# A change to a kernel

A Trainium2 kernel in raw Bass. Each change is traced through the code before it is run; then its result is given, and at the end why.

## The inputs

From the reference program:

~~~python
D_MODEL = 1024
BATCH = 1
SEQ = 512
DEPTH = 1
GRID_W = 64
CTX_LEN = 256
HEAD_DIM = 64
NA_WIDTH = D_MODEL // 2
NA_HEADS = NA_WIDTH // HEAD_DIM
NA_WIN_ROWS = 8
NA_WIN_COLS = 16
LRU_WIDTH = D_MODEL - NA_WIDTH
LRU_BLOCKS = 8
LRU_BLOCK = LRU_WIDTH // LRU_BLOCKS
CONV_W = 4
CONV_LEFT = (CONV_W - 1) // 2
LRU_C = 8.0
MIX_WIDTH = NA_WIDTH + LRU_WIDTH
IN_COLS = 3 * NA_WIDTH + 2 * LRU_WIDTH
SPLITS = (NA_WIDTH, 2 * NA_WIDTH, 3 * NA_WIDTH, 3 * NA_WIDTH + LRU_WIDTH)
N_EXPERTS = 16
N_GROUPS = 4
EXPERTS_PER_GROUP = N_EXPERTS // N_GROUPS
TOP_K = 2
EXPERT_FF = D_MODEL // 2
N_MOD = 6
ATTN_SCALE = HEAD_DIM ** -0.5
EPS = 1e-6
NEG_INF = -1e30
kernel_name = "hybrid_natten_rglru_groupmoe_dit"
~~~

The reference program's inputs, by name, type and shape:

~~~text
x: float32 [1, 512, 1024]
c: float32 [1, 1024]
ctx: float32 [1, 256, 1024]
c_ctx: float32 [1024]
w_mod: float32 [1, 1024, 6144]
b_mod: float32 [1, 6144]
norm_mix: float32 [1, 1024]
norm_ffn: float32 [1, 1024]
w_in: float32 [1, 1024, 2560]
w_out: float32 [1, 1024, 1024]
q_gain: float32 [1, 64]
k_gain: float32 [1, 64]
na_bias: float32 [1, 8, 15, 31]
conv_w: float32 [1, 4, 512]
conv_b: float32 [1, 512]
lru_w_r: float32 [1, 2, 8, 64, 64]
lru_b_r: float32 [1, 2, 512]
lru_w_i: float32 [1, 2, 8, 64, 64]
lru_b_i: float32 [1, 2, 512]
lru_lambda: float32 [1, 2, 512]
router_w: float32 [1024, 16]
router_b: float32 [16]
exp_w1: float32 [1, 16, 1024, 512]
exp_w3: float32 [1, 16, 1024, 512]
exp_w2: float32 [1, 16, 512, 1024]
~~~

## The kernel

This version passes the check below. Parts that the changes do not touch are left out, as marked.

~~~python
import concourse.bass as bass
from concourse import mybir
from contextlib import ExitStack
F32 = mybir.dt.float32
F32R = mybir.dt.float32r
I32 = mybir.dt.int32
U32 = mybir.dt.uint32
ALU = mybir.AluOpType
ACT = mybir.ActivationFunctionType
AX = mybir.AxisListType
P = 128
D = 1024
KD = D // P
T = 512
C = 256
NT = T // P
NC = C // P
GW = 64
GR = T // GW
# ... lines 20 to 22 left out
KW = 16
# ... lines 24 to 26 left out
NE = 16
# ... lines 28 to 31 left out
QC = P // GR
KC = 2 * KW
KCOL0 = [0, QC - KW // 2, 2 * QC - KW // 2, GW - KC]
BROW = (GR - 1) * TC + QC + KC
PAD = 64
UL = 1 + C + 3 + T + 2
UO = UL - 3
XO = C + 3
R = 32
CB = P // R
# ... lines 42 to 48 stand in the diff
C_BMOD, C_NMIX, C_NFFN, C_CW, C_CB, C_BR, C_BI, C_LAM, C_C, C_CC, C_QG, C_KG, NCOL = (
    0, 48, 56, 64, 80, 84, 92, 100, 108, 116, 124, 125, 126)
def build(nc, x, c, ctx_in, c_ctx, w_mod, b_mod, norm_mix, norm_ffn, w_in, w_out, q_gain, k_gain, na_bias,
# ... lines 52 to 60 stand in the diff
    with ctx:
        def sb(name, shape, dt=F32):
            return ctx.enter_context(nc.sbuf_tensor(name, shape, dt))
        def sem(name):
            return ctx.enter_context(nc.semaphore(name))
        def placed(name, words, shape):
            tensor = sb(name, shape)
            return tensor, nc.sbuf_base - 4 * words
        ring, ring_at = placed("ring", NSLOT * CH, [P, NSLOT, CH])
        pre, pre_at = placed("pre", 22560, [P, 22560])
        hx, hx_at = placed("hx", 6144, [P, 6144])
        mix, mix_at = placed("mix", 2 * MW * T, [P, 2 * MW, T])
        gax = sb("gax", [P, D])
# ... lines 74 to 76 left out
        ones = sb("ones", [P, P])
# ... lines 78 to 84 left out
        small = sb("small", [P, 64])
# ... lines 86 to 102 left out
        rows = pre[0:NCOL, LT0:LT0 + P]
        hxT = hx[:, :].rearrange("p (k t) -> p k t", k=KD)
        x2 = hx[:, 0:4096].rearrange("p (j d) -> p j d", j=NT)
# ... lines 106 to 108 left out
        qsq = mixf[:, 0:2 * W].rearrange("p (b t) -> p b t", b=2)
        knat = mixf[:, 2 * W:4 * W].rearrange("p (b t) -> p b t", b=2)
        mod_row = pre[:, 6144:8192]
        row_sum = small[:, 32:34]
        ffn_row = small[:, 36:60].rearrange("p (z k) -> p z k", z=3)
        hsum = sb("hsum", [P, 2, 2, H])
        ytmp = pre[:, 15872:15872 + 512]
        sq_out = pre[:, 20480:20480 + D]
# ... lines 117 to 185 stand in the diff
        csem = [sem(f"expert_chunk{i}") for i in range(11)]
        def cols(w, n0, n=512):
            return w[:, n0:n0 + n].rearrange("(k p) n -> p k n", p=P)
        wm, wi, wo = w_mod[0], w_in[0], w_out[0]
        GB = (0, 1)
        YB = (2, 7)
        XB = ((0, 1), (3, 4), (0, 1), (3, 4))
        LB = (5, 5, 5, 6)
# ... lines 194 to 214 left out
        PW = 256
# ... lines 216 to 221 left out
        NH = len(homes)
# ... lines 223 to 230 left out
        H_, Y_ = B[2], B[5]
# ... lines 232 to 245 left out
        def _(sp):
            for r0, n, src in param_rows[5:]:
                sp.dma_start(pre[r0:r0 + n, LT0:LT0 + P], src).then_inc(rows_in, 16)
            for j in range(NT):
                sp.dma_start(xs[:, j, :], x[0, P * j:P * (j + 1), :]).then_inc(xsem[j], 16)
            for j in range(NC):
                sp.dma_start(xs[:, NT + j, :], ctx_in[0, P * j:P * (j + 1), :]).then_inc(xsem[NT + j], 16)
            def pieces(n0, n1):
                for n in range(n0, n1):
                    if n < 2:
                        sp.wait_ge(mod_ps, 4)
                    else:
                        sp.wait_ge(macc, n - 1)
                    sp.dma_start(piece(n), cols(wm, 2 * D + PW * n, PW)).then_inc(psem[n % 2], 16)
            for i, (name, src, s_, free) in enumerate(stream):
                if name == "q":
                    pieces(0, 8)
                if name == "o0":
                    pieces(8, 12)
                if free:
                    sp.wait_ge(*free)
                sp.dma_start(ring[:, s_, :].rearrange("p (k n) -> p k n", k=KD), src).then_inc(wsem[s_], 16)
# ... lines 268 to 274 stand in the diff
                                         "(p k) n -> p k n", p=P)).then_inc(csem[n % NH], 16)
                else:
                    sp.dma_start(chunk2(e), exp_w2[0, ORDER[e]].rearrange("(p k) n -> p k n", p=P)).then_inc(
                        csem[n % NH], 16)
            sp.wait_ge(lru_done, MW)
            fetch(0)
            sp.wait_ge(v_ps, NT + NC)
            fetch(1)
            sp.wait_ge(macc, NP)
            fetch(2)
            sp.wait_ge(sc_max, 2 * NPAIR)
            sp.wait_ge(sc_ps, 2 * NPAIR)
            fetch(3)
            fetch(4)
# ... lines 289 to 312 stand in the diff
            link_n = [0]
            def link(ins):
                link_n[0] += 1
                ins.then_inc(pch, 1)
                pool.wait_ge(pch, link_n[0])
            link(g.memset(ident[:], 0.0))
            g.affine_select(out=ident[:], in_=ident[:], compare_op=ALU.not_equal, fill=1.0, base=0,
                            pattern=[[-1, P]], channel_multiplier=1).then_inc(ident_s, 1)
            g.memset(ones[:], 1.0).then_inc(consts_ready, 1)
            g.memset(epsc[:], EPS).then_inc(consts_ready, 1)
# ... lines 323 to 332 stand in the diff
            pool.wait_ge(gw_z, 3)
            g.dma_start(gax[0:1, :], b_mod[0:1, 2 * D:3 * D]).then_inc(misc_in, 16)
            g.dma_start(gfx[0:1, :], b_mod[0:1, 5 * D:6 * D]).then_inc(misc_in, 16)
            _, landed, val = chunk("mod3")
            pool.wait_ge(landed, val)
            for d in range(2):
                for gi, w in enumerate((lru_w_r, lru_w_i)):
                    for q in range(2):
                        g.dma_start(pre[HD * q:HD * (q + 1), 13568:15616].rearrange(
                            "p (d g m n) -> p d g m n", d=2, g=2, m=MW)[:, d, gi, :, HD * q:HD * (q + 1)],
                            w[0, d].rearrange("(m q) k n -> q k m n", q=2)[q]).then_inc(gw_in, 16)
            tz = table.rearrange("(a b) -> a b", a=1)
            link(g.memset(l_h[0:1, 0:PAD], 0.0))
            g.dma_start(tz[:, 0:PAD], l_h[0:1, 0:PAD]).then_inc(tab_in, 16)
            g.dma_start(tz[:, PAD + H * TR * TC:2 * PAD + H * TR * TC], l_h[0:1, 0:PAD]).then_inc(tab_in, 16)
            g.dma_start(l_i[0:H, 0:TR * TC], na_bias[0].rearrange("h a b -> h (a b)")).then_inc(tab_z, 16)
            pool.wait_ge(tab_z, 16)
            link(g.tensor_copy(l_q[0:H, 0:TR * TC], l_i[0:H, 0:TR * TC][:, ::-1]))
            g.dma_start(tz[:, PAD:PAD + H * TR * TC].rearrange("a (h k) -> (a h) k", h=H),
                        l_q[0:H, 0:TR * TC]).then_inc(tab_in, 16)
# ... lines 353 to 365 left out
            for v, q0 in enumerate((0, QC, GW - QC)):
# ... lines 367 to 371 left out
                for h in range(H):
                    dst = bm[:, v, h, :].rearrange("p (j r) -> p r j", r=GR)
                    if v == 0:
                        link(g.affine_select(out=dst, in_=view(h, 0, KC), compare_op=ALU.is_ge, fill=NEG,
                                             base=GR * (KW // 2) + GR - 1, pattern=[[0, GR], [GR, KC]],
                                             channel_multiplier=-1))
# ... lines 378 to 380 left out
                    elif v == 1:
                        link(g.affine_select(out=dst, in_=view(h, 0, KC), compare_op=ALU.is_ge, fill=NEG,
                                             base=GR - 1, pattern=[[0, GR], [GR, KC]], channel_multiplier=-1))
                        link(g.affine_select(out=dst, in_=dst, compare_op=ALU.is_ge, fill=NEG,
                                             base=GR * (KW - 1), pattern=[[0, GR], [-GR, KC]],
                                             channel_multiplier=1))
                    else:
                        link(g.affine_select(out=dst, in_=view(h, 0, KC), compare_op=ALU.is_ge, fill=NEG,
                                             base=GR * (KW + KW // 2 - 1), pattern=[[0, GR], [-GR, KC]],
                                             channel_multiplier=1))
                        link(g.affine_select(out=dst[:, :, 0:KW], in_=dst[:, :, 0:KW], compare_op=ALU.is_ge,
                                             fill=NEG, base=-GR * (KW // 2) + GR - 1,
                                             pattern=[[0, GR], [GR, KW]], channel_multiplier=-1))
            g.nop().then_inc(bm_ready, 1)
            pool.wait_ge(v_ev, NT + NC)
            g.dma_start(V[0:HD, 6:9, :], V[HD:P, 0:3, :]).then_inc(vodd_in, 16)
            g.dma_start(V[HD:P, 6:9, :], V[0:HD, 1:4, :]).then_inc(vodd_in, 16)
            pool.wait_ge(v_ps, NT + NC)
# ... lines 399 to 483 stand in the diff
            for r0, n, src in param_rows[:5]:
                act.dma_start(pre[r0:r0 + n, LT0:LT0 + P], src).then_inc(rows_in, 16)
            for r0, src in ((C_QG, q_gain), (C_KG, k_gain)):
                for q in range(2):
                    act.dma_start(pre[r0:r0 + 1, LT0 + HD * q:LT0 + HD * (q + 1)], src).then_inc(rows_in, 16)
            act.wait_ge(cols_ready, 1)
            a.activation(cs[:].rearrange("p k s -> p s k"),
                         col[:, C_C:C_C + 16].rearrange("p (s k) -> p s k", s=2), ACT.Silu).then_inc(cs_ready, 1)
            act.wait_ge(lam_ready, 1)
            a.activation(lam[:, 1, :], lam[:, 0, :], ACT.Exp, scale=-1.0).then_inc(lam_ready, 1)
            for j in range(NT + NC):
                act.wait_ge(xsem[j], 16)
                a.activation(hx[:, D * j:D * (j + 1)], xs[:, j, :], ACT.Square, accum_out=small[:, j:j + 1]).then_inc(ssq_ready, 1)
            act.wait_ge(ssq_ready, NT + NC)
            act.wait_ge(consts_ready, 3)
            a.activation(small[:, 8:8 + NT + NC], small[:, 0:NT + NC], ACT.Sqrt, scale=1.0 / D,
                         bias=epsc[:]).then_inc(srt_ready, 1)
            def mod_rows(n):
                act.wait_ge(mod_ps, n + 1)
                a.activation(mod_row[:, 512 * n:512 * (n + 1)], B[6][:, :], ACT.Copy).then_inc(mod_ev, 1)
# ... lines 504 to 619 left out
            def router_rows(j, h, done):
# ... lines 621 to 623 left out
                a.activation(h2T[:, j % 2, 4 * h:4 * h + 4, :].rearrange("p k t -> p (k t)"), B[XB[j][h]][:, :],
                             ACT.Copy).then_inc(done, 1)
            square2(2)
            root2(2, 3)
            act.wait_ge(o_ps, NPAIR)
            router_rows(0, 0, h2_ev)
            router_rows(1, 0, h2_ev)
            act.wait_ge(h2_ev2, 2)
# ... lines 632 to 636 left out
            act.wait_ge(logit_in, NT + 1)
            a.activation(rt[:, 0:NT * NE], rt[:, 256:256 + NT * NE], ACT.Sigmoid).then_inc(aff_ready, 1)
            for j in (2, 3):
                act.wait_ge(roots_set, j)
                a.activation(xn[:, j, :].rearrange("p (q h m) -> p h q m", q=CB, h=2),
                             x2[:, j, :].rearrange("p (h q m) -> p h q m", q=CB, h=2), ACT.Copy,
                             scale=small[:, 24 + j:25 + j]).then_inc(xn2_ready, 1)
            a.activation(esil[:, 0:1], epsc[:], ACT.Silu).then_inc(sil_warm, 1)
# ... lines 645 to 703 stand in the diff
            link_n = [0]
            def link(ins):
# ... lines 706 to 713 stand in the diff
                v.memset(uraw[:, m, :], 0.0).then_inc(vz, 1)
# ... lines 715 to 725 stand in the diff
            link(v.tensor_scalar(half_b[:], col[:, C_BR:C_BR + 16], 0.5, None, ALU.mult))
            link(v.tensor_scalar(small[:, 30:31], col[:, C_QG:C_QG + 1], HD ** -0.5, None, ALU.mult))
            link(v.tensor_scalar(lam[:, 5, :], col[:, C_LAM:C_LAM + 8], -1.0, None, ALU.mult))
            v.tensor_tensor(lam[:, 0, :], lam[:, 5, :], col[:, C_LAM:C_LAM + 8], ALU.max).then_inc(lam_ready, 1)
            dve.wait_ge(lam_ready, 2)
            link(v.tensor_scalar(lam[:, 2, :], lam[:, 1, :], 2.0, None, ALU.add))
            link(v.reciprocal(lam[:, 2, :], lam[:, 2, :]))
            link(v.tensor_tensor(lam[:, 2, :], lam[:, 2, :], lam[:, 1, :], ALU.mult))
# ... lines 734 to 742 left out
            v.tensor_scalar(lam[:, 2, :], lam[:, 1, :], -4.0, None, ALU.mult).then_inc(lam_ready, 1)
            v.tensor_scalar(lam[:, 4, :], lam[:, 1, :], 2.0, None, ALU.mult).then_inc(lam_ready, 1)
            dve.wait_ge(srt_ready, 1)
# ... lines 746 to 753 left out
            for half in range(2):
                dve.wait_ge(rows2_ps, half + 1)
                part, aa = mod1[:, 8 * half:8 * half + 8, :], a1[:, 4 * half:4 * half + 4, :]
# ... lines 757 to 767 left out
            def mod_piece(n):
                src = piece(n)
# ... lines 770 to 774 left out
                if quarter in (0, 3):
                    dst = (gax if quarter == 0 else gfx)[:, PW * (n % 4):PW * (n % 4 + 1)]
                else:
                    dst = acct[:, PW * (n % 2):PW * (n % 2 + 1)]
# ... lines 779 to 810 left out
            def kq_evac(i):
                dve.wait_ge(kq_t, i + 1)
                j, dst, gain = (i, kT, col[:, C_KG:C_KG + 1]) if i < NT + NC else (i - NT - NC, qT, small[:, 30:31])
# ... lines 814 to 881 left out
            def broadcast_row(i):
                dst = (gax, gfx)[i // 2]
# ... lines 884 to 919 left out
            def out_rows(p):
# ... lines 921 to 992 left out
            wk = [rt[:, 1100 + 8 * n:1100 + 8 * n + 2 * NT].rearrange("p (k j) -> p k j", k=2) for n in range(4)]
# ... lines 994 to 1037 left out
            ins.then_inc(rank_m, 1)
            oh_both = rt[:, 2 * NTE:4 * NTE].rearrange("p (k j e) -> p k j e", k=2, j=NT)
            picked = rt[:, 5 * NTE:7 * NTE].rearrange("p (k j e) -> p k j e", k=2, j=NT)
            def both(a, w):
                return a.unsqueeze(1).to_broadcast([P, 2, NT, w])
# ... lines 1043 to 1047 left out
            dve.wait_ge(rank_ps, 1)
            link(v.tensor_scalar(ntile.rearrange("p (m g) -> p m g", g=NG),
                                 B[1][:, NTE:NTE + NE].rearrange("p (g m) -> p m g", g=NG), float(R + 1), R / 2 - 0.5,
                                 ALU.max, ALU.add))
            link(v.tensor_scalar(ntile, ntile, ROUND, None, ALU.add))
            link(v.tensor_scalar(ntile, ntile, -ROUND, 1.0 / R, ALU.add, ALU.mult))
            link(v.tensor_tensor_scan(upto, ones[:, 0:NE], ntile, 0.0, ALU.mult, ALU.add))
            link(v.tensor_tensor(basev.rearrange("p (g m) -> p m g", g=NG), upto.rearrange("p (m g) -> p m g", g=NG),
                                 ntile.rearrange("p (m g) -> p m g", g=NG), ALU.subtract))
            link(v.tensor_tensor(picked, oh_both, both(B[1][:, 0:NTE].rearrange("p (j e) -> p j e", j=NT), NE),
                                 ALU.mult))
# ... lines 1059 to 1084 stand in the diff
            link(v.tensor_scalar(half, half, -ROUND / R, -1.0, ALU.add, ALU.add))
            link(v.scalar_tensor_tensor(out=end, in0=half, scalar=4.0, in1=end, op0=ALU.mult, op1=ALU.subtract))
# ... lines 1087 to 1100 stand in the diff
                return ab2[:, z, :].unsqueeze(2).to_broadcast([P, KD, R])
            def blocks(ap):
# ... lines 1103 to 1112 stand in the diff
                if not isinstance(n, int) or n:
                    dve.wait_ge(h_ps, n)
                dve.wait_ge(xm_scaled, n + 1)
                v.tensor_tensor(blocks(hsT), blocks(xm), wide(1), ALU.add).then_inc(hs_ready, 1)
            def gated(n):
                dve.wait_ge(sil_ready, n + 1)
                if not isinstance(n, int) or n:
                    dve.wait_ge(t2_ev, n)
                v.tensor_tensor(eact, esil, H_[:, P:2 * P], ALU.mult).then_inc(act_ready, 1)
                if not isinstance(n, int) or n:
                    dve.wait_ge(yt_ps, n)
                dve.wait_ge(act_ready, n + 1)
# ... lines 1125 to 1137 stand in the diff
            take_rows(0, 1)
            dve.wait_ge(plan_in, 1)
            dve.wait_ge(gf_ev, 1)
            last = dve.value_load(plan[0:1, 3 * NE - 1:3 * NE], min_val=NE // 2 - 1, max_val=MAXT // 4 - 1)
            def tile_step(n):
                shift_rows(n + 1)
                gated(n)
            def take_ahead(h, i):
# ... lines 1146 to 1155 left out
            with dve.Fori(1, last) as h:
                for i in range(4):
                    tile_step(4 * h + i + 1)
                    scaled(h, i)
                    take_ahead(h, i)
            for i in range(2):
                tile_step(4 * last + i + 1)
                scaled(last, i)
                if i < 1:
                    take_ahead(last, i)
# ... lines 1166 to 1171 stand in the diff
            pe.wait_ge(rows_in, 16 * 14)
            pe.wait_ge(ident_s, 1)
            pe.wait_ge(bank_z, 2)
            te.transpose(B[7][:, 0:NCOL], rows, ident[0:NCOL, 0:NCOL]).then_inc(cols_ps, 1)
            def modulation(n):
                slot, s, val = chunk(f"mod{n}")
                pe.wait_ge(s, val)
                if n:
                    pe.wait_ge(mod_ev, n)
# ... lines 1181 to 1184 left out
                ins.then_inc(mod_ps, 1)
            pe.wait_ge(cols_ready, 1)
            pe.wait_ge(cs_ready, 1)
            modulation(0)
            pe.wait_ge(xn_ready, NT + NC)
            for k in range(KD):
                if k >= 3:
                    pe.wait_ge(tr_ev, k - 2)
# ... lines 1193 to 1280 left out
            def broadcast_row(i):
                src = (gax, gfx)[i // 2]
# ... lines 1283 to 1415 left out
            pe.wait_ge(ot_ev, NPAIR)
            logits(3)
            pe.wait_ge(macc, NP)
            pe.wait_ge(x2_ready, 2 * NT)
            for q in range(CB):
                ins = te.matmul(B[7][R * q:R * (q + 1), 0:QD], ones[:, 0:R], gfx[:, QD * q:QD * (q + 1)], start=True,
                                stop=True)
            ins.then_inc(gf_ps, 1)
            pe.wait_ge(rank_m, 1)
            te.matmul(B[1][:, 0:NT * NE], tri[:], sel_m, start=True, stop=False)
# ... lines 1426 to 1437 stand in the diff
                    pe.wait_ge(act_ready, n)
                for k in range(KD):
                    if first and k % 4 == 0:
                        pe.wait_ge(csem[(3 * e + k // 4) % NH], landed_at[3 * e + k // 4])
                    w = chunk13(e, k // 4)
                    for q in range(CB):
                        ins = te.matmul(H_[R * q:R * (q + 1), 0:2 * P].rearrange("p (w n) -> p w n", w=2),
                                        hsT[:, R * k:R * (k + 1)], w[:, k % 4, :, P * q:P * (q + 1)], start=(k == 0),
                                        stop=(k == KD - 1))
                    if k == KD // 2 - 1:
                        ins.then_inc(half_ps, 1)
                ins.then_inc(h_ps, 1)
            def rows_out(n1, e):
                pe.wait_ge(t2_ev, n1)
                pe.wait_ge(y_ev, n1)
                pe.wait_ge(csem[(3 * e + 2) % NH], landed_at[3 * e + 2])
# ... lines 1454 to 1461 left out
            for e in range(NE):
                tiles = pe.value_load(plan[0:1, e:e + 1], min_val=1, max_val=MAXT)
                base = pe.value_load(plan[0:1, NE + ORDER[e]:NE + ORDER[e] + 1], min_val=2, max_val=MAXT) if e else 0
# ... lines 1465 to 1491 left out
~~~

## The check

Each version is built for the chip and then run in the instruction-level simulator with its race detector on. The run must end, and the outputs must be finite and agree with the reference within bounds. A version can fail by a data race, a semaphore race, a deadlock, NaN or inf, wrong values, a read of memory that it has not written, or a refusal by the build. The simulator fills memory that was never written with NaN and refuses most reads of bytes that still belong to an earlier tile.

## Change 1, to the kernel above

~~~diff
--- before.py
+++ after.py
@@ -42,7 +42,6 @@
 QD = D // CB
 MAXT = 60
 ORDER = [EG * (i % NG) + i // NG for i in range(NE)]
-TRASH = T * CB
 ROUND = 1.5 * 2.0 ** 28
 NSLOT = 4
 CH = 4096
@@ -52,9 +51,9 @@
           conv_w, conv_b, lru_w_r, lru_b_r, lru_w_i, lru_b_i, lru_lambda, router_w, router_b,
           exp_w1, exp_w3, exp_w2, out):
     table = nc.dram_tensor("bias_table_padded", (2 * PAD + H * TR * TC,), F32, kind="Internal").ap()
-    xn_dram = nc.dram_tensor("xn_quarters", (TRASH, QD), F32, kind="Internal").ap()
-    out_rows = out[0].rearrange("t (q n) -> (t q) n", q=CB)
-    xn_cols = xn_dram.rearrange("(r c q) n -> c r (q n)", c=GW, q=CB)
+    slot_rows = nc.dram_tensor("slot_rows", (MAXT * R, D), F32, kind="Internal").ap()
+    slot_sums = nc.dram_tensor("slot_sums", (MAXT * R, D), F32, kind="Internal").ap()
+    residual_rows = nc.dram_tensor("residual_rows", (NT, P, D), F32, kind="Internal").ap()
     x_cols = x[0].rearrange("(r c) d -> c r d", c=GW)
     out_cols = out[0].rearrange("(r c) d -> c r d", c=GW)
     ctx = ExitStack()
@@ -117,69 +116,50 @@
         xn = pre[:, 0:4096].rearrange("p (b d) -> p b d", b=NT)
         h2T = pre[:, 13312:15360].rearrange("p (b k t) -> p b k t", b=2, k=KD)
         rt = pre[:, 12288:14336]
-        xg = [pre[:, 20480:20736], hx[:, 4608:4864], hx[:, 5504:5760], hx[:, 5760:6016]]
+        xg = [hx[:, 4096 + 2 * QD * a:4096 + 2 * QD * (a + 1)] for a in range(2)]
         xm = pre[:, 20736:20992]
         hsT = pre[:, 20992:21248]
         esil = pre[:, 21248:21376]
         eact = pre[:, 21376:21504]
         eT = pre[:, 21504:21632]
-        ysb = [pre[:, 21632:21888], pre[:, 21888:22144], hx[:, 4864:5120], hx[:, 5120:5376]]
+        ysb = [gax[:, 2 * QD * a:2 * QD * (a + 1)] for a in range(2)]
         gfx4 = pre[:, 22144:22400]
         rws = pre[:, 22400:22528].rearrange("p (k e) -> p k e", k=KD)
         shift_sum = pre[:, 22528:22528 + NE]
         tri = sb("tri", [P, P])
-        tok_id = sb("tok_id", [P, NT], I32)
-        tok_f = sb("tok_f", [P, NT])
-        tile_n, row_n = sb("tile_n", [P, 2, NT]), sb("row_n", [P, 2, NT])
-        cnt_id = sb("cnt_id", [P, P], I32)[:]
+        slot_of = sb("slot_of", [P, 2 * NT], I32)
         sel_m = rt[:, 256:256 + NT * NE]
         before = rt[:, 1200:1200 + (NT + 1) * NE]
-        oh_row = h2T[:, 1, 0:2, :].rearrange("p k t -> p (k t)").rearrange("p (n r) -> p n r", r=R)
-        oh_tile = pre[:, 14592:14592 + 8 * MAXT].rearrange("p (b n) -> p b n", b=8)
-        oh_val = pre[:, 15424:15424 + 16 * MAXT].rearrange("p (b n) -> p b n", b=8)
         counts = sb("counts", [P, 4, NE])
-        cnt_row = sb("cnt_row", [P, P])
-        slot_tok = nc.alloc_sbuf_tensor_at("slot_tok", [P, 64], I32, offset=hx_at + 4 * 4096)
-        gate_tab = hx[:, 4160:4160 + MAXT]
-        idx_f = hx[:, 4224:4224 + MAXT]
-        cur_g = [nc.alloc_sbuf_tensor_at(f"cur_g{par}", [P, 1], I32, offset=hx_at + 4 * (5408 + 8 * par))
-                 for par in range(4)]
-        cur_s = [nc.alloc_sbuf_tensor_at(f"cur_s{par}", [P, 1], I32, offset=hx_at + 4 * (5376 + 8 * par))
-                 for par in range(4)]
-        cur_r = [nc.alloc_sbuf_tensor_at(f"cur_r{par}", [P, 1], I32, offset=hx_at + 4 * (5440 + 8 * par))
-                 for par in range(4)]
-        rr = [gax[:, QD * i:QD * (i + 1)] for i in range(4)]
-        lane4 = sb("lane4", [P, 1])
-        pad_i = nc.alloc_sbuf_tensor_at("pad_i", [P, 64], I32, offset=hx_at + 4 * 4320)
-        pad_row = hx[:, 4384:4384 + 64]
+        expert_sums = [[ring[:, k, D * j:D * (j + 1)] for j in range(NT)] for k in range(2)]
+        residual_back = pre[:, 2 * CH:3 * CH].rearrange("p (j d) -> p j d", j=NT)
         plan = sb("plan", [1, 3 * NE], I32)
         gatew = sb("gatew", [P, 2, NT])
         B = [ctx.enter_context(nc.psum_tensor(f"bank{i}", [P, 512], F32)) for i in range(8)]
-        names = """pool_step slots_turned vz tr_ev2 xn_out1 rows_in ident_s consts_ready cols_ps cols_ready cs_ready
-            ssq_ready srt_ready xn_ready tr_ps tr_ev mod_ps mod_ev rows2_ps hx_ready lam_ready u_ps
-            u_ev conv_done g_ps g_ev macc red_ps red_ev gbc_ps gbc_ev gate_ps gate_a gate_i gate_t
-            gate_q lru_free lru_done kq_ps kq_sq kq_ss kq_rt kq_ev kq_t kq_done v_ps v_ev vodd_in
-            tab_z tab_in raw_in bm_ready sc_ps sc_max prob_ready prob_done pt_ps pt_ev o_ps ot_ev
-            xr_in y_ps x2_ready sq2 rt2 xn2_ready h2_ps h2_ev lg_ps aff_ready dch ach pch gw_z gw_in
-            rank_m oh_ready oh_used rank_ps plan_in xn_out tok_ready sil_ready t2_ev fin_out misc_in
-            rw_in h_ps hs_ready yt_ps y_ev cur_g_ready cur_s_ready acc_in gf_ps gf_ev lane_set
-            sil_warm pad_ready bank_z row_sum_ready scale_ready hc_ready h2_ev2 rows_taken xm_scaled
-            act_ready ffn_in half_ps rws_ready logit_in roots_set cur_r_ready y_scaled act_step
-            all_out""".split()
-        (pool_step, slots_turned, vz, tr_ev2, xn_out1, rows_in, ident_s, consts_ready, cols_ps,
-         cols_ready, cs_ready, ssq_ready, srt_ready, xn_ready, tr_ps, tr_ev, mod_ps, mod_ev, rows2_ps,
-         hx_ready, lam_ready, u_ps, u_ev, conv_done, g_ps, g_ev, macc, red_ps, red_ev, gbc_ps, gbc_ev,
-         gate_ps, gate_a, gate_i, gate_t, gate_q, lru_free, lru_done, kq_ps, kq_sq, kq_ss, kq_rt, kq_ev,
-         kq_t, kq_done, v_ps, v_ev, vodd_in, tab_z, tab_in, raw_in, bm_ready, sc_ps, sc_max, prob_ready,
-         prob_done, pt_ps, pt_ev, o_ps, ot_ev, xr_in, y_ps, x2_ready, sq2, rt2, xn2_ready, h2_ps, h2_ev,
-         lg_ps, aff_ready, dch, ach, pch, gw_z, gw_in, rank_m, oh_ready, oh_used, rank_ps, plan_in,
-         xn_out, tok_ready, sil_ready, t2_ev, fin_out, misc_in, rw_in, h_ps, hs_ready, yt_ps, y_ev,
-         cur_g_ready, cur_s_ready, acc_in, gf_ps, gf_ev, lane_set, sil_warm, pad_ready, bank_z,
-         row_sum_ready, scale_ready, hc_ready, h2_ev2, rows_taken, xm_scaled, act_ready, ffn_in,
-         half_ps, rws_ready, logit_in, roots_set, cur_r_ready, y_scaled, act_step, all_out) = [sem(n) for n in names]
-        xg_in = [sem(f"rows_in{par}") for par in range(4)]
-        y_in = [sem(f"sums_in{par}") for par in range(4)]
-        r_in = [sem(f"old_rows_in{par}") for par in range(4)]
+        names = """
+            vz tr_ev2 rows_in ident_s consts_ready cols_ps cols_ready cs_ready ssq_ready srt_ready xn_ready
+            tr_ps tr_ev mod_ps mod_ev rows2_ps hx_ready lam_ready u_ps u_ev conv_done g_ps g_ev macc red_ps
+            red_ev gbc_ps gbc_ev gate_ps gate_a gate_i gate_t gate_q lru_free lru_done kq_ps kq_sq kq_ss
+            kq_rt kq_ev kq_t kq_done v_ps v_ev vodd_in tab_z tab_in raw_in bm_ready sc_ps sc_max prob_ready
+            prob_done pt_ps pt_ev o_ps ot_ev xr_in y_ps x2_ready sq2 rt2 xn2_ready h2_ps h2_ev lg_ps
+            aff_ready dch ach pch gw_z gw_in rank_m rank_ps plan_in sil_ready t2_ev misc_in rw_in h_ps
+            hs_ready yt_ps y_ev gf_ps gf_ev sil_warm bank_z row_sum_ready scale_ready hc_ready h2_ev2
+            rows_taken xm_scaled act_ready ffn_in half_ps rws_ready logit_in roots_set slots_turned res_out
+            slots_out res_back sums_added act_step pool_step all_out""".split()
+        (
+         vz, tr_ev2, rows_in, ident_s, consts_ready, cols_ps, cols_ready, cs_ready, ssq_ready, srt_ready,
+         xn_ready, tr_ps, tr_ev, mod_ps, mod_ev, rows2_ps, hx_ready, lam_ready, u_ps, u_ev, conv_done, g_ps,
+         g_ev, macc, red_ps, red_ev, gbc_ps, gbc_ev, gate_ps, gate_a, gate_i, gate_t, gate_q, lru_free,
+         lru_done, kq_ps, kq_sq, kq_ss, kq_rt, kq_ev, kq_t, kq_done, v_ps, v_ev, vodd_in, tab_z, tab_in,
+         raw_in, bm_ready, sc_ps, sc_max, prob_ready, prob_done, pt_ps, pt_ev, o_ps, ot_ev, xr_in, y_ps,
+         x2_ready, sq2, rt2, xn2_ready, h2_ps, h2_ev, lg_ps, aff_ready, dch, ach, pch, gw_z, gw_in, rank_m,
+         rank_ps, plan_in, sil_ready, t2_ev, misc_in, rw_in, h_ps, hs_ready, yt_ps, y_ev, gf_ps, gf_ev,
+         sil_warm, bank_z, row_sum_ready, scale_ready, hc_ready, h2_ev2, rows_taken, xm_scaled, act_ready,
+         ffn_in, half_ps, rws_ready, logit_in, roots_set, slots_turned, res_out, slots_out, res_back,
+         sums_added, act_step, pool_step, all_out) = [sem(n) for n in names]
+        xg_in = [sem(f"rows_in{a}") for a in range(2)]
+        y_out = [sem(f"sums_out{a}") for a in range(2)]
+        back_in = [sem(f"sums_back{j}") for j in range(NT)]
         xsem = [sem(f"x_in{j}") for j in range(NT + NC)]
         psem = [sem(f"mod_piece{i}") for i in range(2)]
         wsem = [sem(f"chunk_in{i}") for i in range(NSLOT)]
@@ -268,7 +248,9 @@
             pieces(12, NP)
             def fetch(n):
                 e, part = n // 3, n % 3
-                if part < 2:
+                if n == 3 * NE:
+                    sp.dma_start(residual_back, residual_rows.rearrange("j p d -> p j d")).then_inc(res_back, 16)
+                elif part < 2:
                     for w, src in enumerate((exp_w1, exp_w3)):
                         sp.dma_start(chunk13(e, part)[:, :, w, :],
                                      src[0, ORDER[e], 512 * part:512 * (part + 1), :].rearrange(
@@ -289,24 +271,23 @@
             sp.wait_ge(y_ps, 2 * NT)
             for n in range(5, 8):
                 fetch(n)
-            sp.wait_ge(xn_out, 8 * NT)
-            sp.wait_ge(xn_out1, 8 * NT)
+            sp.wait_ge(slots_out, 16 * 2 * NT)
             fetch(8)
             sp.wait_ge(h2_ps, 2 * NT)
-            sp.wait_ge(acc_in, 16 * NT)
-            sp.wait_ge(slots_turned, 1)
-            sp.wait_ge(xg_in[0], 16)
-            sp.wait_ge(xg_in[1], 16)
+            sp.wait_ge(res_out, 16 * NT)
             fetch(9)
+            sp.wait_ge(plan_in, 1)
             fetch(10)
-            sp.wait_ge(plan_in, 1)
-            for n in range(NH, 3 * NE):
+            for n in range(NH, 3 * NE + 1):
                 e, part = (n - NH) // 3, (n - NH) % 3
                 if part == 0 or n == NH:
                     after = sp.value_load(plan[0:1, NE + ORDER[e + 1]:NE + ORDER[e + 1] + 1], min_val=2, max_val=MAXT)
                 sp.wait_ge((half_ps, h_ps, yt_ps)[part], after)
                 fetch(n)
-            sp.wait_ge(all_out, 1)
+            for j in range(NT):
+                sp.wait_ge(sums_added, 2 * (j + 1))
+                sp.dma_start(out_cols[QC * j:QC * (j + 1)], expert_sums[0][j]).then_inc(all_out, 16)
+            sp.wait_ge(all_out, 16 * NT)
         @block.gpsimd
         def _(pool):
             g = nc.gpsimd
@@ -323,10 +304,6 @@
             link(g.memset(tri[:], 1.0))
             g.affine_select(out=tri[:], in_=tri[:], compare_op=ALU.is_gt, fill=0.0, base=0,
                             pattern=[[1, P]], channel_multiplier=-1).then_inc(consts_ready, 1)
-            link(g.iota(tok_id[:], [[QC, NT]], base=1, channel_multiplier=GW))
-            link(g.tensor_copy(tok_f[:], tok_id[:]))
-            link(g.iota(cnt_id, [[1, P]], base=0, channel_multiplier=0))
-            g.tensor_copy(cnt_row[:], cnt_id).then_inc(tok_ready, 1)
             g.memset(gax[:], 0.0).then_inc(gw_z, 1)
             g.memset(gfx[:], 0.0).then_inc(gw_z, 1)
             g.memset(pre[:, 13568:15616], 0.0).then_inc(gw_z, 1)
@@ -399,85 +376,28 @@
             for j in range(NT):
                 g.dma_start(x2[:, j, :],
                             x_cols[QC * j:QC * (j + 1)]).then_inc(xr_in, 16)
-            for j in range(NT):
-                pool.wait_ge(xn2_ready, j + 1)
-                g.dma_start(xn_cols[QC * j:QC * (j + 1)], xn[:, j, :]).then_inc((xn_out, xn_out1)[j % 2], 16)
             pool.wait_ge(x2_ready, 2 * NT)
             for j in range(NT):
-                g.dma_start(out_cols[QC * j:QC * (j + 1)], x2[:, j, :]).then_inc(acc_in, 16)
-            link(g.iota(pad_i[:], [[0, 16], [P, 4]], base=TRASH, channel_multiplier=1))
-            link(g.tensor_copy(pad_row, pad_i[:]))
-            pool.wait_ge(lane_set, CB)
-            g.tensor_tensor(pad_row, pad_row, lane4[:].to_broadcast([P, 64]), ALU.subtract).then_inc(pad_ready, 1)
-            def gather(index, par):
-                g.indirect_dma_start(out=xg[par], out_offset=None, in_=xn_dram, in_offset=bass.IndirectOffsetOnAxis(
-                    ap=index.bitcast(U32), axis=0), bounds_check=TRASH - 1, oob_is_err=False).then_inc(xg_in[par], 16)
-            def old_rows(par):
-                g.indirect_dma_start(out=rr[par], out_offset=None, in_=out_rows, in_offset=bass.IndirectOffsetOnAxis(
-                    ap=cur_r[par][:].bitcast(U32), axis=0), bounds_check=TRASH - 1, oob_is_err=False).then_inc(r_in[par], 16)
-            def scatter(par):
-                g.indirect_dma_start(out=out_rows, out_offset=bass.IndirectOffsetOnAxis(
-                    ap=cur_s[par][:].bitcast(U32), axis=0), in_=ysb[par], in_offset=None, bounds_check=TRASH - 1,
-                    oob_is_err=False).then_inc(y_in[par], 16)
-            pool.wait_ge(xn_out, 8 * NT)
-            pool.wait_ge(xn_out1, 8 * NT)
+                g.dma_start(residual_rows[j], x2[:, j, :]).then_inc(res_out, 16)
+            pool.wait_ge(xn2_ready, NT)
             pool.wait_ge(slots_turned, 1)
-            for n in range(4):
-                gather(slot_tok[:, n:n + 1], n)
+            for k in range(2):
+                for j in range(NT):
+                    g.indirect_dma_start(out=slot_rows, out_offset=bass.IndirectOffsetOnAxis(
+                        ap=slot_of[:, NT * k + j:NT * k + j + 1].bitcast(U32), axis=0), in_=xn[:, j, :], in_offset=None,
+                        bounds_check=MAXT * R - 1, oob_is_err=False).then_inc(slots_out, 16)
             pool.wait_ge(plan_in, 1)
-            pool.wait_ge(acc_in, 16 * NT)
             last = pool.value_load(plan[0:1, 3 * NE - 1:3 * NE], min_val=NE // 2 - 1, max_val=MAXT // 4 - 1)
-            def fetch_rows(h, i):
-                indexed = pool.snap(4 * h + i - 3)
-                pool.wait_ge(cur_g_ready, indexed)
+            stored = pool.snap(64 * last + 64)
+            for a in range(2):
+                pool.wait_ge(y_out[a], stored)
                 pool.sem_inc(pool_step, 1)
-                gather(cur_g[i][:], i)
-            def fetch_old(h, i):
-                if isinstance(h, int):
-                    pool.wait_ge(cur_r_ready, 4 * h + i + 1)
-                else:
-                    indexed = pool.snap(4 * h + i + 1)
-                    pool.wait_ge(cur_r_ready, indexed)
-                pool.sem_inc(pool_step, 1)
-                old_rows(i)
-            def store_rows(h, i):
-                indexed, scaled, stored = (pool.snap(n) for n in (4 * h + i + 1, 4 * h + i + 2, 16 * h))
-                pool.wait_ge(cur_s_ready, indexed)
-                pool.wait_ge(y_ev, scaled)
-                pool.wait_ge(y_in[i], stored)
-                pool.sem_inc(pool_step, 1)
-                scatter(i)
-            pool.wait_ge(cur_g_ready, 1)
-            gather(cur_g[0][:], 0)
-            fetch_old(0, 0)
-            fetch_old(0, 1)
-            for i in range(4):
-                pool.wait_ge(cur_g_ready, i + 2)
-                gather(cur_g[(i + 1) % 4][:], (i + 1) % 4)
-                fetch_old((i + 2) // 4, (i + 2) % 4)
-                pool.wait_ge(cur_s_ready, i + 1)
-                pool.wait_ge(y_ev, i + 2)
-                scatter(i)
-            with pool.Fori(1, last) as h:
-                for i in range(4):
-                    if i < 3:
-                        fetch_rows(h + 1, i + 1)
-                    else:
-                        fetch_rows(h + 2, 0)
-                    if i < 2:
-                        fetch_old(h, i + 2)
-                    else:
-                        fetch_old(h + 1, i - 2)
-                    store_rows(h, i)
-            for i in range(4):
-                if i < 2:
-                    fetch_old(last, i + 2)
-                store_rows(last, i)
-            for i in range(4):
-                landed = pool.snap(16 * last + 16)
-                pool.wait_ge(y_in[i], landed)
-                pool.sem_inc(pool_step, 1)
-            pool.sem_inc(all_out, 1)
+            for j in range(NT):
+                for k in range(2):
+                    g.indirect_dma_start(out=expert_sums[k][j], out_offset=None, in_=slot_sums,
+                                         in_offset=bass.IndirectOffsetOnAxis(
+                                             ap=slot_of[:, NT * k + j:NT * k + j + 1].bitcast(U32), axis=0),
+                                         bounds_check=MAXT * R - 1, oob_is_err=False).then_inc(back_in[j], 16)
         @block.scalar
         def _(act):
             a = nc.scalar
@@ -645,59 +565,56 @@
             def gate_half(n):
                 act.wait_ge(h_ps, n + 1)
                 a.activation(esil, H_[:, 0:P], ACT.Silu).then_inc(sil_ready, 1)
-            def gather_index(h, i):
-                act.wait_ge(xg_in[i], 16 * h)
-                act.wait_ge(rows_taken, 4 * h + i - 3)
-                a.activation(cur_g[i][:], slot_tok[:, bass.ds(4 * h + i, 1)], ACT.Copy).then_inc(cur_g_ready, 1)
-            def old_index(h, i):
+            def slot_tiles(rows, h, a):
+                return rows[bass.ds((4 * h + 2 * a) * R, 2 * R), :].rearrange("(i t) (q n) -> t q i n", i=2, q=CB)
+            def load_rows(h, a):
                 if not isinstance(h, int) or h:
-                    act.wait_ge(r_in[i], 16 * h)
+                    act.wait_ge(rows_taken, 4 * h + 2 * a - 2)
                     act.sem_inc(act_step, 1)
-                a.activation(cur_r[i][:], slot_tok[:, bass.ds(4 * h + i, 1)], ACT.Copy).then_inc(cur_r_ready, 1)
-            def scatter_index(h, i):
-                if not isinstance(h, int) or h:
-                    act.wait_ge(y_in[i], 16 * h)
-                    act.sem_inc(act_step, 1)
-                a.activation(cur_s[i][:], slot_tok[:, bass.ds(4 * h + i, 1)], ACT.Copy).then_inc(cur_s_ready, 1)
+                src = slot_tiles(slot_rows, h, a)
+                for q in range(CB):
+                    act.dma_start(xg[a][R * q:R * (q + 1), :].rearrange("t (i n) -> t i n", i=2),
+                                  src[:, q]).then_inc(xg_in[a], 16)
+            def store_sums(h, a):
+                act.wait_ge(y_ev, 4 * h + 2 * a + 3)
+                act.sem_inc(act_step, 1)
+                dst = slot_tiles(slot_sums, h, a)
+                for q in range(CB):
+                    act.dma_start(dst[:, q],
+                                  ysb[a][R * q:R * (q + 1), :].rearrange("t (i n) -> t i n", i=2)).then_inc(y_out[a], 16)
             act.wait_ge(sil_warm, 1)
-            act.wait_ge(slots_turned, 1)
+            act.wait_ge(slots_out, 16 * 2 * NT)
+            load_rows(0, 0)
+            load_rows(0, 1)
             act.wait_ge(plan_in, 1)
             last = act.value_load(plan[0:1, 3 * NE - 1:3 * NE], min_val=NE // 2 - 1, max_val=MAXT // 4 - 1)
             def activation(gt):
                 if not isinstance(gt, int) or gt:
                     act.wait_ge(act_ready, gt)
                 gate_half(gt)
-            def index_ahead(h, i):
-                if i < 2:
-                    gather_index(h + 1, i + 2)
-                else:
-                    gather_index(h + 2, i - 2)
-            old_index(0, 0)
-            old_index(0, 1)
-            gather_index(1, 0)
             activation(0)
-            gather_index(1, 1)
-            old_index(0, 2)
-            for i in range(4):
-                activation(i + 1)
-                index_ahead(0, i)
-                old_index((i + 3) // 4, (i + 3) % 4)
-                scatter_index(0, i)
+            load_rows(1, 0)
+            activation(1)
+            activation(2)
+            load_rows(1, 1)
+            activation(3)
+            store_sums(0, 0)
             with act.Fori(1, last) as h:
-                for i in range(4):
-                    activation(4 * h + i + 1)
-                    index_ahead(h, i)
-                    if i < 1:
-                        old_index(h, i + 3)
-                    else:
-                        old_index(h + 1, i - 1)
-                    scatter_index(h, i)
-            for i in range(3):
-                activation(4 * last + i + 1)
-                if i < 1:
-                    old_index(last, i + 3)
-                scatter_index(last, i)
-            scatter_index(last, 3)
+                activation(4 * h)
+                load_rows(h + 1, 0)
+                activation(4 * h + 1)
+                store_sums(h - 1, 1)
+                activation(4 * h + 2)
+                load_rows(h + 1, 1)
+                activation(4 * h + 3)
+                store_sums(h, 0)
+            activation(4 * last)
+            activation(4 * last + 1)
+            store_sums(last - 1, 1)
+            activation(4 * last + 2)
+            activation(4 * last + 3)
+            store_sums(last, 0)
+            store_sums(last, 1)
         @block.vector
         def _(dve):
             v = nc.vector
@@ -706,8 +623,6 @@
                 link_n[0] += 1
                 ins.then_inc(dch, 1)
                 dve.wait_ge(dch, link_n[0])
-            for q in range(CB):
-                v.memset(lane4[R * q:R * (q + 1), :], float(q - CB)).then_inc(lane_set, 1)
             v.memset(B[6][:, :], 0.0).then_inc(bank_z, 1)
             v.memset(B[7][:, :], 0.0).then_inc(bank_z, 1)
             for m in range(2):
@@ -715,11 +630,6 @@
             dve.wait_ge(ident_s, 1)
             v.tensor_reduce(row_sum, ident[:].rearrange("p (q r) -> p r q", q=4)[:, 0:2, :], AX.X,
                             ALU.add).then_inc(row_sum_ready, 1)
-            dve.wait_ge(tok_ready, 1)
-            link(v.tensor_scalar(small[:, 60:61], tok_f[:, 0:1], 1.0 / (GR * GW), -0.4375 - 1.0 / (GR * GW), ALU.mult, ALU.add))
-            link(v.tensor_scalar(small[:, 60:61], small[:, 60:61], ROUND / R, None, ALU.add))
-            link(v.tensor_scalar(small[:, 60:61], small[:, 60:61], -ROUND / R, 1.0 - GR * GW, ALU.add, ALU.mult))
-            link(v.tensor_scalar(tok_f[:], tok_f[:], small[:, 60:61], None, ALU.add))
             dve.wait_ge(cols_ps, 1)
             v.tensor_copy(col[:], B[7][:, 0:NCOL]).then_inc(cols_ready, 1)
             dve.wait_ge(cols_ready, 1)
@@ -1059,26 +969,8 @@
             link(v.tensor_reduce(wk[0], picked, AX.X, ALU.add))
             link(v.tensor_tensor(picked, oh_both, both(basev.unsqueeze(1).to_broadcast([P, NT, NE]), NE), ALU.mult))
             link(v.tensor_reduce(wk[1], picked, AX.X, ALU.add))
-            link(v.tensor_scalar(wk[2], wk[0], 0.5 - R / 2, ROUND, ALU.add, ALU.add))
-            link(v.tensor_scalar(wk[2], wk[2], -ROUND, None, ALU.add))
-            link(v.scalar_tensor_tensor(out=tile_n[:], in0=wk[2], scalar=1.0 / R, in1=wk[1], op0=ALU.mult,
-                                        op1=ALU.add))
-            link(v.tensor_tensor(row_n[:], wk[0], wk[2], ALU.subtract))
-            dve.wait_ge(tok_ready, 1)
-            tile_f, row_f = (a[:].rearrange("p k j -> p (k j)") for a in (tile_n, row_n))
-            def match(dst, numbers, n0, n1, w):
-                return v.tensor_tensor(dst[:, n0:n1, :], cnt_row[:, 0:w].unsqueeze(1).to_broadcast([P, n1 - n0, w]),
-                                       numbers[:, n0:n1].unsqueeze(2).to_broadcast([P, n1 - n0, w]), ALU.is_equal)
-            link(match(oh_tile, tile_f, 0, 2 * NT, MAXT))
-            v.tensor_tensor(oh_val[:, :, 0:MAXT].rearrange("p (k j) n -> p k j n", k=2),
-                            oh_tile.rearrange("p (k j) n -> p k j n", k=2),
-                            both(tok_f[:].unsqueeze(2).to_broadcast([P, NT, MAXT]), MAXT),
-                            ALU.mult).then_inc(oh_ready, 1)
-            v.tensor_tensor(oh_val[:, :, MAXT:2 * MAXT], oh_tile,
-                            gatew[:].rearrange("p k j -> p (k j)").unsqueeze(2).to_broadcast([P, 2 * NT, MAXT]),
-                            ALU.mult).then_inc(oh_ready, 1)
-            match(oh_row, row_f, 0, 2 * NT, R).then_inc(oh_ready, 1)
-            link(v.memset(slot_tok[:, MAXT:64], 0))
+            v.scalar_tensor_tensor(out=slot_of[:].rearrange("p (k j) -> p k j", k=2), in0=wk[1], scalar=float(R),
+                                   in1=wk[0], op0=ALU.mult, op1=ALU.add).then_inc(slots_turned, 1)
             end, half = (a[:, NE - 1:NE] for a in (upto, halves_n))
             link(v.tensor_scalar(half, end, 0.25, 0.375, ALU.mult, ALU.add))
             link(v.tensor_scalar(half, half, ROUND / R, None, ALU.add))
@@ -1087,14 +979,6 @@
             link(v.scalar_tensor_tensor(out=ntile[:, NE - 1:NE], in0=end, scalar=4.0, in1=ntile[:, NE - 1:NE],
                                         op0=ALU.add, op1=ALU.add))
             v.tensor_copy(plan[0:1, :], counts[0:1, 1:4, :].rearrange("p a e -> p (a e)")).then_inc(plan_in, 1)
-            dve.wait_ge(oh_used, 1)
-            found = B[6][:, 0:MAXT]
-            dve.wait_ge(pad_ready, 1)
-            link(v.scalar_tensor_tensor(out=idx_f, in0=found, scalar=0.0, in1=pad_row[:, 0:MAXT], op0=ALU.is_equal,
-                                        op1=ALU.mult))
-            link(v.scalar_tensor_tensor(out=idx_f, in0=found, scalar=float(CB), in1=idx_f, op0=ALU.mult, op1=ALU.add))
-            v.tensor_scalar(slot_tok[:, 0:MAXT], idx_f, lane4[:], None, ALU.add).then_inc(slots_turned, 1)
-            link(v.tensor_copy(gate_tab, B[6][:, MAXT:2 * MAXT]))
             dve.wait_ge(gf_ps, 1)
             v.tensor_copy(gfx4, B[7][:, 0:QD]).then_inc(gf_ev, 1)
             def wide(z):
@@ -1103,10 +987,10 @@
                 return ap.rearrange("p (b t) -> p b t", b=KD)
             def take_rows(h, i):
                 n = 4 * h + i
-                dve.wait_ge(xg_in[i], 16 * h + 16)
+                dve.wait_ge(xg_in[i // 2], 64 * h + 64)
                 if not isinstance(n, int) or n:
                     dve.wait_ge(hs_ready, n)
-                v.transpose(xm.rearrange("p (h k t) -> p h k t", h=2, k=4), xg[i].rearrange("p (h t k) -> p h k t", h=2, k=4)).then_inc(rows_taken, 1)
+                v.transpose(xm.rearrange("p (h k t) -> p h k t", h=2, k=4), xg[i // 2][:, QD * (i % 2):QD * (i % 2 + 1)].rearrange("p (h t k) -> p h k t", h=2, k=4)).then_inc(rows_taken, 1)
                 dve.wait_ge(rows_taken, n + 1)
                 v.tensor_tensor(blocks(xm), blocks(xm), wide(0), ALU.mult).then_inc(xm_scaled, 1)
             def shift_rows(n):
@@ -1125,13 +1009,10 @@
                 v.transpose(eT.rearrange("p (b t) -> p b t", b=4), eact.rearrange("p (t b) -> p b t", b=4)).then_inc(t2_ev, 1)
             def scaled(h, i):
                 if not isinstance(h, int) or h:
-                    dve.wait_ge(y_in[i], 16 * h)
+                    dve.wait_ge(y_out[i // 2], 64 * h)
                 dve.wait_ge(yt_ps, 4 * h + i + 1)
-                v.scalar_tensor_tensor(out=ysb[i], in0=Y_[:, 0:QD], scalar=gate_tab[:, bass.ds(4 * h + i, 1)],
-                                       in1=gfx4, op0=ALU.mult, op1=ALU.mult).then_inc(y_scaled, 1)
-                dve.wait_ge(r_in[i], 16 * h + 16)
-                dve.wait_ge(y_scaled, 4 * h + i + 1)
-                v.tensor_tensor(ysb[i], ysb[i], rr[i], ALU.add).then_inc(y_ev, 1)
+                v.tensor_tensor(ysb[i // 2][:, QD * (i % 2):QD * (i % 2 + 1)], Y_[:, 0:QD], gfx4,
+                                ALU.mult).then_inc(y_ev, 1)
             dve.sem_inc(y_ev, 1)
             take_rows(0, 0)
             shift_rows(0)
@@ -1166,6 +1047,15 @@
             gated(4 * last + 3)
             scaled(last, 2)
             scaled(last, 3)
+            dve.wait_ge(res_back, 16)
+            for j in range(NT):
+                dve.wait_ge(back_in[j], 32)
+                for k, base in enumerate((residual_back, None)):
+                    if k:
+                        dve.wait_ge(sums_added, 2 * j + 1)
+                    v.scalar_tensor_tensor(out=expert_sums[0][j], in0=expert_sums[k][j], scalar=gatew[:, k, j:j + 1],
+                                           in1=expert_sums[0][j] if k else base[:, j, :], op0=ALU.mult,
+                                           op1=ALU.add).then_inc(sums_added, 1)
         @block.tensor
         def _(pe):
             te = nc.tensor
@@ -1426,12 +1316,6 @@
             te.matmul(B[1][:, 0:NT * NE], ones[:], before[:, 0:NT * NE], start=False, stop=True)
             te.matmul(B[1][:, NT * NE:(NT + 1) * NE], ones[:], before[:, NT * NE:(NT + 1) * NE], start=True,
                       stop=True).then_inc(rank_ps, 1)
-            pe.wait_ge(oh_ready, 3)
-            for n in range(2 * NT):
-                for q in range(CB):
-                    ins = te.matmul(B[6][R * q:R * (q + 1), 0:2 * MAXT], oh_row[:, n, :], oh_val[:, n, :],
-                                    start=(n == 0), stop=(n == 2 * NT - 1))
-            ins.then_inc(oh_used, 1)
             def products(n, e, first):
                 pe.wait_ge(hs_ready, n + 1)
                 if not isinstance(n, int) or n:
~~~

### Trace

**Step 1. The diff by hunk.**
- Constants: `TRASH` goes.
- DRAM: `xn_dram` and `out_rows` go. `slot_rows` and `slot_sums` (1920 x 1024 each) and `residual_rows` (4 x 128 x 1024) come in.
- SBUF: `xg` becomes two 512-word buffers at hx 4096..5120, and `ysb` two halves of `gax`. `slot_of` is new, `expert_sums` lies in ring slots 0 and 1, `residual_back` in pre 8192..12288. The one-hot, index and gate tables go.
- Semaphores: `slots_out`, `res_out`, `res_back`, `sums_added`, `xg_in[2]`, `y_out[2]`, `back_in[4]`.
- SP: new waits before fetches 8 to 10, an extra fetch 48, and the output DMAs.
- Pool: token ids go. Residual store, eight scatters and eight final gathers come in.
- ACT: index copies give way to `load_rows` and `store_sums`.
- DVE: lane and token setup go, `slot_of` comes in, `take_rows` and `scaled` change, and a closing combine is added.
- PE: the one-hot matmuls into `B[6]` go.

**Step 2. Slot numbers.** The old code took a tile from `wk[0]` rounded down to a multiple of 32, divided by 32, plus `wk[1]`, and a row from the remainder. So `wk[0]` is a zero-based rank and `wk[1]` a base in tiles. The new `slot_of = wk[1]*32 + wk[0]` is the same slot: base 2, rank 37 gives 101, which is tile 3 row 5. Small integers are exact in fp32 and go to I32. `slots_turned` orders Pool behind the write.

**Step 3. Layout of a row.** `xn[:, j, :]` is ordered (q h m), and a `slot_rows` row holds it whole. `slot_tiles` gives t=32, q=4, i=2, n=256. `load_rows` writes partitions 32q..32q+31, each with 2 x 256 words. `take_rows` reads `xg[i // 2]` at column 256*(i%2), so the lanes match the old gather. Results are stored by q back to columns 256q, natural order. The residual and `out_cols` share the x2 token order. No mismatch here.

**Step 4. Can a load overwrite rows in use?** `load_rows(1, 0)` waits `rows_taken` 2, meaning tiles 0 and 1 are transposed. `load_rows(1, 1)` waits 4. In the loop, h=1 issues `load_rows(2, 0)` at 6, after tile 5. Each load adds four times 16, and the reader waits 64h+64; the next load starts only after that reader, so 64 cannot be filled by a later DMA. This keeps the Trainium skill's DMA rule that only the full count means landed. Last trip: h=last-1 loads group `last`, whose rows end at most at 58*32+64 = 1920, in bounds.

**Step 5. Stores and reuse of `ysb`.** `y_ev` starts at 1 through `dve.sem_inc(y_ev, 1)`. Store (0,0) waits 3: tiles 0 and 1 scaled. Store (0,1) waits 5, and (1,0) waits 7. `scaled(1,0)` waits `y_out[0]` at 64, all four DMAs of store (0,0). After group `last` the total is 64*last+64, which is what Pool awaits. Closed by these counts.

**Step 6. Does ACT block itself?** `activation(3)` needs gated(2), while store (0,0) needs scaled tile 1, which follows gated(2). Next, `activation(4)` comes before `load_rows(2,0)`, whose `rows_taken` 6 comes from tile 5, taken ahead of gated(4). Then comes `activation(5)`, and store (0,1) needs scaled tile 3, after gated(4), already fed. Tile 4's take needs `load_rows(1,0)`, issued after activation(0). The printed steps advance; the body of `take_ahead` is left out, and its call sites fit this order. The tail issues activations up to 4*last+3, then the final stores.

**Step 7. SP's removed waits.** Fetch 9 loses `slots_turned` and `xg_in`. `slots_out` at 128 already implies `slots_turned`, since Pool waits on it before the scatters. Fetch 10 keeps `plan_in`. `res_out` 64 covers reads of x2, and `slots_out` reads of xn. The homes list is left out.

**Step 8. Fetch 48.** n=48 gives e=12, part=1: `h_ps` against the base after expert 12, hence chunk 37 is done, and 48%11 = 37%11 = 4. Whether home 4 is pre 8192..12288 is left out. Nothing printed contradicts it.

**Step 9. Closing combine.** Pool gathers into ring 0 and 1 after both `y_out` totals, which need every y tile and so every PE read of the last chunks. Each `back_in[j]` receives 32 and DVE waits 32. The k=1 operation waits `sums_added` 2j+1, and SP waits 2(j+1). All SBUF operands start at partition 0. Operands are fp32, and `gatew` supplies a [P,1] scalar. Ordered.

**Step 10. Who writes every row that `load_rows` reads?** The only writer of `slot_rows` is the scatter, 8 DMAs x 128 rows = 1024 rows. The tensor has 1920. `load_rows` reads whole tiles, 32 rows of each q, through tile 4*last+3. Counts per expert are not multiples of 32, and `ntile` gives every expert at least two tiles (`float(R + 1)` under `ALU.max`), so an expert with 40 tokens leaves rows 40..63 without a writer. `last` is at least 7, so at least 32 tiles (1024 rows) are read. Exactly 32 would need every expert to hold exactly 64 tokens. No memset or DMA fills `slot_rows` in the printed code.

**Step 11. Did the old code have that read?** No. Padding slots got an index at or above `TRASH`, and `bounds_check` with `oob_is_err=False` skipped them, leaving old bytes in `xg`, over `hx` and `pre` ranges used before. The new load is a plain DMA with no skip, so never-written DRAM goes into `xg`.

**Step 12. Does the garbage stay harmless?** A padding token is one column of `hsT` and one output row of each product, and the final gathers name only real slots. The final output would therefore stay finite. The read still occurs: the bytes are the simulator's NaN fill, they pass through `v.transpose`, the scale by `wide(0)`, matmul and Silu, and are stored in `slot_sums`. The check rejects reads of unwritten memory, and non-finite values on the way, regardless of the final output.

**Step 13. Weighing.** Synchronisation, bounds and layout hold as far as the printed lines go. The padding rows are read on practically any routing, from the first group: tiles 0 and 1 belong to the first expert, and any count below 64 leaves holes. This is met at the first `load_rows`, before any later effect. The expected failure is a read of never-written DRAM, with a NaN report the nearest alternative. A pass remains possible if the simulator leaves DRAM padding unchecked.

Verdict before the run: it reads memory that it has not written, or goes out of bounds (chance of passing: 30 in 100).

### Result

The version produced NaN or inf.

~~~text
NonfiniteError: slot_rows has 7424 nan elements, 45.3125%
~~~

## Trying a fix

Step 10 found it. The message's 7424 of 16384 elements are one `load_rows` DMA, 64 rows by 256 words of `slot_rows`: 29 rows lack a writer, so 35 were scattered. This repair fills all `MAXT * R` rows before the scatters; the zeroed `pre` columns supply the source.

~~~diff
--- before.py
+++ after.py
@@ -158,4 +158,5 @@
          ffn_in, half_ps, rws_ready, logit_in, roots_set, slots_turned, res_out, slots_out, res_back,
          sums_added, act_step, pool_step, all_out) = [sem(n) for n in names]
+        slots_clear = sem("slots_clear")
         xg_in = [sem(f"rows_in{a}") for a in range(2)]
         y_out = [sem(f"sums_out{a}") for a in range(2)]
@@ -309,8 +310,11 @@
             g.memset(pre[:, 13568:15616], 0.0).then_inc(gw_z, 1)
             pool.wait_ge(gw_z, 3)
+            for n in range(MAXT * R // P):
+                g.dma_start(slot_rows[P * n:P * (n + 1), :], pre[:, 13568:13568 + D]).then_inc(slots_clear, 16)
             g.dma_start(gax[0:1, :], b_mod[0:1, 2 * D:3 * D]).then_inc(misc_in, 16)
             g.dma_start(gfx[0:1, :], b_mod[0:1, 5 * D:6 * D]).then_inc(misc_in, 16)
             _, landed, val = chunk("mod3")
             pool.wait_ge(landed, val)
+            pool.wait_ge(slots_clear, 16 * (MAXT * R // P))
             for d in range(2):
                 for gi, w in enumerate((lru_w_r, lru_w_i)):
~~~

Fifteen DMAs of 128 rows fill all 1920 rows, after `gw_z` 3 and before the gate weights enter their source. The wait for 240 also puts the fills before the scatters, so every padding row is zero and stays finite. It needs one more semaphore and no SBUF. The main remaining risk is a fault that the early stop hid: the home of `residual_back`, the paired buffers' counts in the loops, or the closing combine. Chance of passing: 70 in 100.

The patched version passed the check.

The run confirms that filling all 1920 rows of `slot_rows` removes the fault; the patched version was not run on a chip. The risks named in the forecast did not show. The patch cures the unwritten read. It gives up an overlap: Pool waits for 240 before it issues the gate-weight DMAs, because they overwrite the source. With a source that nothing overwrites, such as the 128 columns of `ones` read eight times for each row after a wait for its memset, that wait could stand just before the scatters.

## Why change 1 failed

The deciding rule is the check's: the simulator fills memory that was never written with NaN, and a plain DMA over whole tiles reads the padding too. Before the change, `bounds_check` with `oob_is_err=False` skipped the padding slots.

On a chip (not run), stale bytes would stay in rows that nobody gathers, as far as the printed lines show.

The trace in hindsight. The cause was right: step 10 decided it. The kind of report was not. Step 13 expected "a read of never-written DRAM" and put NaN second, but the message is a `NonfiniteError`.

The path that step 12 follows from `v.transpose` on was not reached: the run reported NaN in `slot_rows` itself, not in a later product.

Step 7 is false in "Fetch 10 keeps `plan_in`": before the change `sp.wait_ge(plan_in, 1)` stood after `fetch(10)`, and the change moves it in front, so fetch 10 gains that wait. This has no part in the failure.

Steps 6 and 8 rested on left-out lines (`take_ahead`, the homes list). The failing run settles step 13's doubt whether DRAM padding is checked: it is. It settles nothing about steps 4 to 9. The patched version changes none of the waits that those steps name, and it passed.

To carry over. When indexed gathers of real rows are replaced by a scatter into a padded DRAM table and whole-tile loads, count the rows written against the rows read, and find who fills the padding before the first load.
